# A change to a kernel

A Trainium2 kernel in raw Bass. Each change is traced through the code before it is run; then its result is given, and at the end why.

## The inputs

From the reference program:

~~~python
D_MODEL = 1024
BATCH = 1
SEQ = 256
DEPTH = 1
GRID_W = 64
CTX_LEN = 256
NH_M = 4
DQK_M = D_MODEL // 8
DV_M = D_MODEL // 4
MLSTM_CHUNK = 128
NH_D = 8
DH_D = D_MODEL // 16
Q_BLOCK = 128
ROPE_BASE = 10000.0
N_EXPERTS = 32
TOP_K = 4
D_FF = D_MODEL
SWIGLU_LIMIT = 7.0
SWIGLU_ALPHA = 1.702
EXPERT_BLOCK = 128
NORM_EPS = 1e-6
SPLIT_SIZES = (NH_M * DQK_M, NH_M * DQK_M, NH_M * DV_M, 4 * NH_M, NH_M * DV_M,
               NH_D * 2 * DH_D, NH_D * 2 * DH_D, NH_D * 2 * DH_D, D_MODEL, D_MODEL)
IN_COLS = sum(SPLIT_SIZES)
DEPTH_2 = 2
N_META = 16
BLOCK = 128
PAD = BLOCK - N_META
D_RNN = D_MODEL
LRU_BLOCKS = 8
LRU_BS = D_RNN // LRU_BLOCKS
LRU_C = 8.0
CONV_A = 4
N_Q_HEADS = 16
N_KV_HEADS = 2
HEAD_DIM = 64
Q_PER_KV = N_Q_HEADS // N_KV_HEADS
WINDOW = 128
Q_DIM = N_Q_HEADS * HEAD_DIM
KV_DIM = N_KV_HEADS * HEAD_DIM
EVEN_IN = 2 * D_RNN + Q_DIM + 2 * KV_DIM
EVEN_MIX = D_RNN + Q_DIM
D_SSM = 2 * D_MODEL
SSD_HEADDIM = 64
SSD_HEADS = D_SSM // SSD_HEADDIM
def setup_inputs(seed=0):
    out = dict(first_inputs(seed))
    for name, value in second_inputs(seed + 1).items():
        if name != "x":
            out[name + "_2"] = value
    return out
def setup_inputs(seed=0):
    import zlib
    import numpy as np
    out = dict(_drawn_inputs(seed))
    spreads = {}
    factors = {'mlstm_norm_g': 15.088,
     'diff_norm_g': 9.536,
     'router_b': 3.156,
     'exp_b1': 8.0,
     'exp_b2': 37.553,
     'l0_lru_b_a_2': 40.372,
     'l0_lru_b_x_2': 8.0,
     'l0_ffn_conv_b_2': 5.439,
     'l1_ssm_conv_b_2': 7.747,
     'l1_ffn_conv_b_2': 8.0,
     'norm2_g': 2.673}
    for name, (base, spread) in spreads.items():
        noise = np.random.default_rng([zlib.crc32(name.encode()), seed]).standard_normal(out[name].shape)
        drawn = base * np.exp(spread * noise) if base else spread * noise
        out[name] = jnp.asarray(drawn.astype(out[name].dtype))
    for name, factor in factors.items():
        out[name] = (out[name] * factor).astype(out[name].dtype)
    return out
~~~

## The kernel

This version passes the check below. Parts that the changes do not touch are left out, as marked.

~~~python
import math
from contextlib import ExitStack
import concourse.bass as bass
from concourse import mybir
import numpy as np
F32 = mybir.dt.float32
I32 = mybir.dt.int32
U32 = mybir.dt.uint32
ALU = mybir.AluOpType
ACT = mybir.ActivationFunctionType
AX_X = mybir.AxisListType.X
P = 128
D = 1024
KT = D // P
T = 256
# ... lines 16 to 226 left out
def lay_out(i):
# ... lines 228 to 236 left out
    out = {
# ... lines 238 to 242 left out
        "w_merge": np.concatenate([units(ga), units(gb), np.stack(merge, axis=1).reshape(8, P, -1)]),
        "w_out": units(i["w_out"][0]),
# ... lines 245 to 266 left out
        self.eng, self.sem, self.n = eng, sem, 0
# ... lines 268 to 273 left out
        self.eng, self.sem, self.i, self.per, self.n = eng, sem, i, per, 0
# ... lines 275 to 282 left out
        self.unit = self.tile = self.out = self.norm = 0
def program(nc, dram, out):
    with ExitStack() as ctx:
        def sb(name, shape, dt=F32):
            return ctx.enter_context(nc.sbuf_tensor(name, shape, dt))
        sems = {}
        def sem(name):
            if name not in sems:
                sems[name] = ctx.enter_context(nc.semaphore(name))
            return sems[name]
        ring = sb("ring", [P, R, UW])
        par = sb("par", [P, NPARAM])
        con = sb("con", [P, NCONST])
        mod = sb("mod", [P, 48, 2])
        hT = sb("hT", [P, KT, L])
        arena = sb("arena", [P, ARENA])
        small = sb("small", [P, 512])
        bank = ctx.enter_context(nc.psum_tensor("bank", [P, 8, 512], F32))
        xT = hT[:, :, META:L]
        class Place:
            at, top = 0, 0
        def take(*shape, at=None):
            n = int(np.prod(shape))
            a = Place.at if at is None else at
            if at is None:
                Place.at += n
            Place.top = max(Place.top, a + n)
            assert a + n <= ARENA, (a + n, ARENA)
            v = arena[:, a:a + n]
            if len(shape) == 2:
                v = v.rearrange("p (a b) -> p a b", a=shape[0])
            if len(shape) == 3:
                v = v.rearrange("p (a b c) -> p a b c", a=shape[0], b=shape[1])
            return v
        def prm(name, a=0, n=1):
            at = PARAM[name][0] + a
            return par[:, at:at + n]
        def cst(name, a=0, n=None):
            at, size = CONST[name]
            return con[:, at + a:at + a + (size if n is None else n)]
        ident, ones = cst("ident"), cst("ones")
        def units_of(name, first, last):
            return [(dram[name][n], UW) for n in range(first, last)]
# ... lines 326 to 334 stand in the diff
        for name in ("w_l0", "w_l0o", "w_up0", "w_down0", "w_l1", "w_l1o", "w_up1", "w_down1"):
            tail += [(dram[name][n], dram[name].shape[2]) for n in range(dram[name].shape[0])]
        TAIL0 = MOE0
        spare = [9216, 15360, 17408, 19456, 21504, 26624, 28672]
        late = 11264
        ES = len(spare) + R + 1
        order, released, used = [], [], 0
        for n in range(NI + 1):
            if n < NI:
                e, groups, first, last = ITEMS[n]
                if first:
                    order += [(e, k) for k in range(KT)]
                if last:
                    released += [(e, k, "expert_used", used + k + 1) for k in range(KT - 1)]
                    released.append((e, KT - 1, "w1_group", groups[-1] + 1))
                    used += KT - 1
            if n > 0:
                e, groups, first, last = ITEMS[n - 1]
                if first:
                    order += [(e, KT + j) for j in range(4)]
                if last:
                    released += [(e, KT + j, "expert_used", used + j + 1) for j in range(3)]
                    released.append((e, KT + 3, "w2_item", n))
                    used += 3
        order = [(0, j) for j in range(EU)] + [unit for unit in order if unit[0]]
        assert len(order) == len(released) == NE * EU
        slot_of, fill_of, fills, last_use = {}, {}, [0] * ES, [None] * ES
        for n, unit in enumerate(order):
            s = n if n < ES else slot_of[released[n - ES][0:2]]
            fills[s] += 1
            slot_of[unit], fill_of[unit] = s, fills[s]
        for e, j, name, count in released:
            last_use[slot_of[e, j]] = (name, count)
        def slot(s):
            if s == ES - 1:
                return arena[:, late:late + UW]
            return arena[:, spare[s]:spare[s] + UW] if s < len(spare) else ring[:, s - len(spare), :]
        def slot_filled(pe, at):
            u = at.unit
            pe.wait_ge(sem(f"filled{u % R}"), 16 * (u // R + 1))
            return u % R
        def out_bank(pe, at):
            b = at.out % NL
# ... lines 378 to 387 left out
                eng.wait_ge(sem("tile_done"), at.tile)
# ... lines 389 to 411 left out
                    mm.then_inc(sem("tile_done") if c == 0 else sem("unit_used"), 1)
# ... lines 413 to 423 left out
                    mm.then_inc(sem("tile_done") if t < tiles - 1 else sem("unit_used"), 1)
                    if behind is not None:
                        behind(unit * tiles + t)
                at.unit += 1
        def project_deep(pe, at, parts, kt, rhs, n, outs=KT, first=None, done=None, a=0):
            for out in range(outs):
                o = out_bank(pe, at)
                for part in range(parts):
                    s = slot_filled(pe, at)
                    for k in range(kt):
                        if out == 0 and first is not None:
                            first(part * kt + k)
                        mm = pe.matmul(o[:, a:n], ring[:, s, k * P:(k + 1) * P], rhs(part * kt + k),
                                       start=(part == 0 and k == 0), stop=(part == parts - 1 and k == kt - 1))
                    mm.then_inc(sem("unit_used"), 1)
                    at.unit += 1
                if done is not None:
                    done(out)
        def x_turns(u):
            return (2 * u - 2, 2 * u - 1) if 1 <= u <= 6 else ()
        NB_NORM = 5
        def norm_squares(act, src, dst, tiles=KT):
            for k in range(tiles):
                act.activation(dst(k), src(k), ACT.Square).then_inc(sem("squares"), 1)
        def norm_sums(pe, at, sq, n, tiles=KT):
            for k in range(tiles):
                pe.wait_ge(sem("squares"), at.norm + k + 1)
                mm = pe.matmul(bank[:, NB_NORM, 0:n], ones, sq(k), start=(k == 0), stop=(k == tiles - 1))
            at.norm += tiles
            mm.then_inc(sem("norm_sum"), 1)
        def norm_root(act, at, dst, n, width, a=0):
            at.norm += 1
            act.wait_ge(sem("norm_sum"), at.norm)
            act.activation(dst, bank[:, NB_NORM, a:n], ACT.Sqrt, bias=cst("eps"), scale=1.0 / width)\
               .then_inc(sem("norm_root"), 1)
        def norm_inverse(dve, at, chain, rs):
            at.norm += 1
            dve.wait_ge(sem("norm_root"), at.norm)
            chain(dve.reciprocal(rs, rs))
        def arrive(eng):
            eng.drain().then_inc(sem("phase"), 1)
        def phase(eng, n):
            arrive(eng)
            eng.wait_ge(sem("phase"), 4 * n)
        def more_barrier(eng, n):
# ... lines 469 to 475 stand in the diff
        u = take(KT, 2 * T)
        qm = take(4, T)
        km = take(4, 2 * T)
        vm_at = Place.at
        vm = take(4, D)
        og = take(KT, T)
        qd = take(NH_D, T)
        kd = take(NH_D, 2 * T)
        vd = take(4, D)
        aout = take(KT, T)
        work = Place.at
        ctxT = qd
        sq = vd
        bout = take(KT, T, at=vm_at)
        rs = small[:, :]
        tmp = small[:, :].rearrange("p (a b) -> p a b", a=2)
        crow = take(2, 2, T)
        rows = Place.at
        grow = take(2, 2, 2 * T)
        brow = take(2, 2 * T)
        arow = take(2, 2 * T)
        mrow = take(2, 2 * T)
        E2 = take(2, 4, T, at=rows)
        PM = take(2, 4, T, at=rows + 2048)
        emt = take(2, T, at=rows + 4096)
        dinv = take(T, at=rows + 4608)
        dabs = take(T, at=rows + 4864)
        cact = sb("cact", [P, 2 * KT, 16])
        ctmp = sb("ctmp", [P, 2 * KT])
        A1 = sb("A1", [P, 2, KT])
        A2 = sb("A2", [P, KT])
        rsc = sb("rsc", [P, TT])
        rconst = sb("rconst", [P, NE])
        gtok = sb("gtok", [P, 4, 16])
        gt1 = sb("gt1", [P, 4, 16])
        gt2 = sb("gt2", [P, 4, 16])
        gt3 = sb("gt3", [P, 4, 16])
        acol = sb("acol", [P, 2, 4, 4])
        lamc = sb("lamc", [P, 8])
        dg = sb("dg", [P, KT])
        mx = sb("mx", [P, 4])
        nm = sb("nm", [P, 2, 4])
        den = sb("den", [P, 2, 4])
# ... lines 519 to 523 left out
        gb = og
# ... lines 525 to 635 left out
        def _(sp):
# ... lines 637 to 644 left out
            for n, (src, width) in enumerate(stream):
                fill(n, src, width)
            known = {0: 0}
            for n, (at, j) in enumerate(order):
# ... lines 649 to 655 left out
                elif s < len(spare):
                    sp.wait_ge(sem("phase"), 4 * 4)
# ... lines 658 to 692 left out
        def _(act):
# ... lines 694 to 698 left out
            for k in range(KT):
                act.activation(sq.rearrange("p a (b c) -> p (a b) c", c=512)[:, k, 0:T], xT[:, k, :], ACT.Square)
                act.activation(sq.rearrange("p a (b c) -> p (a b) c", c=512)[:, k, T:2 * T], ctxT[:, k, :],
                               ACT.Square).then_inc(sem("squares"), 1)
# ... lines 703 to 705 left out
            act.activation(ada[:, 0, :], bank[:, 6, :], ACT.Copy).then_inc(sem("ada_copied"), 1)
            at.unit = KT
            for j in range(2):
                for k in range(KT):
                    act.wait_ge(sem("u_scaled"), KT * j + k + 1)
                    act.activation(u[:, k, j * T:(j + 1) * T], u[:, k, j * T:(j + 1) * T], ACT.Identity,
                                   bias=mod[:, k, j:j + 1]).then_inc(sem("u_ready"), 1)
            def copy_tiles(n_units, dst, width, func=ACT.Copy):
                for n in range(2 * n_units):
                    o, free = tile_out(act, at, n % 2 == 1)
                    act.activation(dst(n), o[:, 0:width], func).then_inc(free, 1)
            def copy_tokens(n_units, dst):
                for n in range(n_units):
                    for t in range(4):
                        o, free = tile_out(act, at, t == 3)
                        act.activation(dst[:, t, n * 256:(n + 1) * 256], o[:, 0:256], ACT.Copy).then_inc(free, 1)
            copy_tiles(2, lambda n: qm[:, n, :], T)
            copy_tiles(2, lambda n: km[:, n, :], 2 * T)
            act.wait_ge(sem("gate_step"), 2)
            chain(act.activation(gt1[:, :, :], gtok[:, :, :], ACT.Abs))
            act.activation(gt1[:, :, :], gt1[:, :, :], ACT.Exp, scale=-1.0).then_inc(sem("gate_step"), 1)
            copy_tokens(4, vm)
            act.wait_ge(sem("gate_step"), 5)
            for d in range(2):
                for kind in range(2):
                    ins = act.activation(grow[0:4, d, kind, :], bank[0:4, 2 * d + kind, :], ACT.Copy)
            ins.then_inc(sem("gate_step"), 1)
            copy_tiles(4, lambda n: og[:, n, :], T, ACT.Sigmoid)
            copy_tiles(4, lambda n: qd[:, n, :], T)
            act.wait_ge(sem("gate_step"), 8)
            act.activation(acol[:, :, :, :], bank[:, 4, 0:32].rearrange("p (a b c) -> p a b c", a=2, b=4),
                           ACT.Copy).then_inc(sem("gate_step"), 1)
            copy_tiles(4, lambda n: kd[:, n, :], 2 * T)
            copy_tokens(4, vd)
            def decay(i):
                act.wait_ge(sem("arg_ready"), i + 1)
                if i >= 2:
                    act.wait_ge(sem("m_fin"), i - 1)
                act.activation(E2[:, i % 2, :, :], E2[:, i % 2, :, :], ACT.Exp)
                act.activation(emt[:, i % 2, :], bank[:, 2 + i % 2, T:2 * T], ACT.Exp).then_inc(sem("decay_ready"), 1)
            def gate_copy(n):
                free = tile_out(act, at, n % 2 == 1)[1]
                act.activation(u[:, n, T:2 * T] if n < 8 else gb[:, n - 8, :], gate_bank(n)[0], ACT.Copy).then_inc(free, 1)
            decay(0)
            for i in range(8):
                if i < 7:
# ... lines 752 to 759 stand in the diff
                    act.wait_ge(sem("unit_used"), at.unit)
                    act.activation(u[:, 6:8, T:2 * T], bank[:, 6, :].rearrange("p (a b) -> p a b", a=2), ACT.Copy)\
                       .then_inc(sem("ada_copied"), 1)
                act.wait_ge(sem("m_sums"), i + 1)
                act.activation(dabs, bank[:, 5, 0:T], ACT.Abs).then_inc(sem("dabs_ready"), 1)
# ... lines 765 to 780 stand in the diff
            for h in range(NH_D):
                if h >= 2:
                    act.wait_ge(sem("a_turned"), 2 * (h - 1))
                for j in range(4):
                    act.wait_ge(sem("negmax"), 4 * h + j + 1)
                    act.activation(PA[:, h % 2, j, :], bank[:, j, :], ACT.Exp, bias=nm[:, h % 2, j:j + 1],
# ... lines 787 to 794 stand in the diff
                                   bank[:, 4 + qt, :].rearrange("p (a b) -> p a b", a=4), ACT.Copy)\
                       .then_inc(sem("aT_ready"), 1)
            head_out(NH_D - 1)
            phase(act, 3)
            act.wait_ge(sem("bout_ready"), NH_D)
            norm_squares(act, lambda k: bout[:, k, :], lambda k: sq8[:, k, :])
            gate_copy(12)
            act.wait_ge(sem("head_sums"), 2)
            act.activation(rs8[:, :, :], bank[:, 0:4, :].rearrange("p a (b c) -> p (a b) c", c=T), ACT.Sqrt,
                           bias=cst("eps"), scale=1.0 / (2 * DH_D)).then_inc(sem("head_root"), 1)
            for n in range(13, 16):
                gate_copy(n)
            phase(act, 4)
            act.wait_ge(sem("bank_read0"), at.out // NL)
            act.wait_ge(sem("bank_read1"), at.out // NL)
            for n in range(8):
                act.activation(u[:, n, T:2 * T], u[:, n, T:2 * T], ACT.Sigmoid).then_inc(sem("gate_sig"), 1)
                act.activation(gb[:, n, :], gb[:, n, :], ACT.Sigmoid).then_inc(sem("gate_sig"), 1)
            for n in range(16):
                tile_skip(at, n % 2 == 1)
            def sqrt_table():
                act.activation(lamc[:, 6:7], cst("eps"), ACT.Sqrt)
            sqrt_table()
            act.wait_ge(sem("merged"), 1)
            for k in range(KT):
                tile_taken(act, at, k % 2 == 1)
                act.activation(sq2[:, k, :], xT[:, k, :], ACT.Square)
                act.activation(u2T[:, k, :], xT[:, k, :], ACT.Copy, scale=A2[:, k:k + 1]).then_inc(sem("squares"), 1)
            at.norm += 1
            act.wait_ge(sem("norm_sum"), at.norm)
            act.activation(rsc[:, :], bank[:, NB_NORM, 0:TT], ACT.Sqrt, bias=cst("eps"), scale=1.0 / D)\
               .then_inc(sem("norm_root"), 1)
            act.activation(lamc[:, 7:8], cst("eps"), ACT.Exp)
            act.wait_ge(sem("u2_turned"), 1)
            for t in range(TT):
                for b in range(2):
                    act.activation(u2tok[:, t, b * 512:(b + 1) * 512], bank[:, turn_bank(t, b), :], ACT.Copy)\
                       .then_inc(sem("u2tok_ready"), 1)
            for t in range(TT):
                act.wait_ge(sem("top_negated"), t + 1)
                act.activation(pg[:, t, 0:NE], lg[:, t, :], ACT.Exp, bias=ntop[:, t:t + 1])\
                   .then_inc(sem("gate_exps"), 1)
            for i, (ka, kb) in enumerate(LEAD_PARTS):
                act.wait_ge(sem("gathered"), i + 1)
# ... lines 839 to 843 left out
            act.activation(pgT[0:2 * NE, :], bank[0:2 * NE, 6, 0:T], ACT.Copy).then_inc(sem("pgT_ready"), 1)
# ... lines 845 to 853 left out
            def gates_turned(q):
# ... lines 855 to 857 left out
                act.activation(sgT[:, q % 2, :], bank[:, 6 if q == QUADS - 1 else 7, 0:T], ACT.Copy)\
                   .then_inc(sem("sgT_ready"), 1)
            def results(n):
                act.wait_ge(sem("w2_item"), n + 1)
                for i, g in enumerate(ITEMS[n][1]):
# ... lines 863 to 868 left out
                    for q in range(4):
                        ins = act.activation(ys[j * GROUP:(j + 1) * GROUP, (g // QUAD) % 2, q * 256:(q + 1) * 256],
                                             bank[q * GROUP:(q + 1) * GROUP, b, col:col + 256], ACT.Copy)
# ... lines 872 to 877 left out
            def hidden(g):
# ... lines 879 to 881 left out
                act.activation(ht[:, g % 2, :], bank[:, hidden_bank(g), :], ACT.Copy).then_inc(sem("ht_ready"), 1)
# ... lines 883 to 885 left out
            for n in range(NI + 2):
                before = ITEMS[n - 1][1] if 1 <= n <= NI else []
                quad, chunk = quad_due(n), chunk_due(n)
                if n == 1:
                    act.wait_ge(sem("bias_step"), 1)
                    act.activation(b1P[:, :, :], bank[:, 7, :].rearrange("p (a b) -> p a b", a=2 * KT), ACT.Copy)\
# ... lines 892 to 914 left out
            with act.If(most > 0):
                more_barrier(act, 1)
                with act.Fori(0, MORE) as b:
                    with act.Fori(0, NE) as r:
# ... lines 919 to 926 left out
                        act.activation(sgT[0:2 * GROUP, 0, :], bank[0:2 * GROUP, 6, 0:T], ACT.Copy).then_inc(sem("sgT_ready"), 1)
                        act.wait_ge(sem("more_used"), i * EU + (R + KT))
                        for g in range(2):
                            act.activation(ht[:, g, :], bank[:, 4 + g, :], ACT.Copy).then_inc(sem("ht_ready"), 1)
# ... lines 931 to 934 left out
                        for g in range(2):
                            for q in range(4):
                                ins = act.activation(ys[g * GROUP:(g + 1) * GROUP, 0, q * 256:(q + 1) * 256],
                                                     bank[q * GROUP:(q + 1) * GROUP, 4, g * 256:(g + 1) * 256], ACT.Copy)
# ... lines 939 to 943 left out
            for k in range(KT):
                act.wait_ge(sem("x2_ready"), k + 1)
                act.activation(sq2[:, k, :], xT[:, k, :], ACT.Square).then_inc(sem("squares"), 1)
# ... lines 947 to 949 left out
            def pre_tiles(g, a=0):
                for k in range(KT):
                    act.wait_ge(sem("h_ready"), at.h + k + 1)
                    act.activation(ym[:, k, a:], hT[:, k, a:], ACT.Copy, scale=prm(g, k)).then_inc(sem("ug_ready"), 1)
                    act.activation(sqb[:, k, a:], hT[:, k, a:], ACT.Square).then_inc(sem("squares"), 1)
                at.h += KT
                norm_root(act, at, rsb[:, a:], L, D, a)
            def result_tiles(parts, g, a=0):
                sqrt_table()
                for k in range(KT):
# ... lines 960 to 962 left out
                    act.activation(sqb[:, k, a:], o[:, a:L], ACT.Square).then_inc(sem("squares"), 1)
                    act.activation(ym[:, k, a:], o[:, a:L], ACT.Copy, scale=prm(g, k)).then_inc(free, 1)
                norm_root(act, at, rsb[:, a:], L, D, a)
            def ffn(n, a=0, a2=0):
                pre_tiles(f"f{n}_pre", a)
                for j in range(FT):
                    if j >= 2:
                        act.wait_ge(sem("ffn_conv"), at.ffn + j - 1)
                    for c in range(2):
                        if j == 0:
                            tile_skip(at, c == 1)
                        else:
                            o, free = tile_out(act, at, c == 1)
                            act.activation(up[:, j % 2, c, 2 + a:], o[:, a:L], ACT.Copy).then_inc(free, 1)
# ... lines 977 to 994 left out
            for n in range(8):
                if n < 2:
                    tile_skip(at, n % 2 == 1)
                else:
                    o, free = tile_out(act, at, n % 2 == 1)
                    act.activation(xr[:, n, 3:], o[:, 0:L], ACT.Copy).then_inc(free, 1)
                if n >= 3:
                    lru_sigmoids(n - 3)
            def gate_tile(n):
                o, free = tile_out(act, at, n % 2 == 1)
                act.activation(ga[:, n, :], o[:, 0:L], ACT.Copy).then_inc(free, 1)
            for n in range(3):
                gate_tile(n)
# ... lines 1008 to 1012 left out
            gate_tile(3)
# ... lines 1014 to 1016 left out
            for n in range(4, 8):
                gate_tile(n)
            act.wait_ge(sem("bank_read0"), at.out // 2)
# ... lines 1020 to 1023 left out
            act.activation(k0[:, :], o[:, 0:L], ACT.Copy).then_inc(free, 1)
# ... lines 1025 to 1027 left out
            act.activation(v0[:, 0:2, :], o[:, 0:2 * P].rearrange("p (a b) -> p a b", a=2), ACT.Copy)
            act.activation(v0[0:META, 2, :], o[0:META, 2 * P:3 * P], ACT.Copy).then_inc(free, 1)
# ... lines 1030 to 1037 left out
            def swa_copy(i):
# ... lines 1039 to 1041 left out
                if i < HEADS2:
                    act.activation(pt[:, i % 4, :], bank[:, 3 + i % 2, 0:3 * P], ACT.Copy).then_inc(sem("pt_ready"), 1)
                else:
                    act.activation(pt[:, i % 4, 0:2 * P], bank[:, 3 + i % 2, 0:2 * P], ACT.Copy)
                    act.activation(pt[0:META, i % 4, 2 * P:3 * P], bank[0:META, 3 + i % 2, 2 * P:3 * P], ACT.Copy)\
                       .then_inc(sem("pt_ready"), 1)
            def swa_result(n):
                act.wait_ge(sem("swa_pv"), n + 1)
                if n < 8:
                    act.activation(mix[:, 8 + n, 0:T], bank[:, 5, 0:T], ACT.Copy).then_inc(sem("swa_result"), 1)
                else:
                    act.activation(mix[:, 8:16, T:L], bank[:, 5, 0:P].rearrange("p (j t) -> p j t", j=8), ACT.Copy)\
                       .then_inc(sem("swa_result"), 1)
            for j in range(10):
# ... lines 1056 to 1058 left out
                if j < 8:
                    o, free = tile_out(act, at, j % 2 == 1)
                    act.activation(q0[:, j, 0:T], o[:, 0:T], ACT.Copy)
                    act.activation(q_end[:, j, :], o[:, T:L], ACT.Copy).then_inc(free, 1)
# ... lines 1063 to 1084 left out
            act.activation(csr[64:64 + SH, :], bank[64:64 + SH, 4, 0:L], ACT.Copy)
            for c, (t0, n) in enumerate(TOK):
                act.activation(csc[0:n, c, :], bank[0:n, 2, c * 64:c * 64 + SH], ACT.Copy, scale=-1.0)
                if c < 2:
                    act.activation(csp[:, 1 - c, :], bank[:, 2, c * 64:c * 64 + SH], ACT.Copy)
                ins = act.activation(dtc[0:n, c, :], bank[0:n, 2, c * 64 + SH:c * 64 + 2 * SH], ACT.Copy)
# ... lines 1091 to 1096 left out
            for n in range(CT):
# ... lines 1098 to 1100 left out
                act.activation(xp[:, n % 4, 3:], o[:, 0:L], ACT.Copy).then_inc(free, 1)
# ... lines 1102 to 1105 left out
            phase(act, 5)
            def ssm_square(n):
                act.wait_ge(sem("ssm_gated"), n + 1)
                act.activation(xb[:, n, LATE:], zs[:, n, LATE:], ACT.Square).then_inc(sem("squares"), 1)
# ... lines 1110 to 1129 left out
        def _(dve):
            at = Count()
            chain = Chain(dve, sem("dve_chain"))
# ... lines 1133 to 1191 left out
                                            ALU.add, ALU.min)
                ins.then_inc(sem("arg_ready"), 1)
            def weights(i):
                dve.wait_ge(sem("decay_ready"), i + 1)
                mask = cst("mask", (i % 2) * 512, 512).rearrange("p (a b) -> p a b", a=2)
                chain(dve.tensor_tensor(E2[:, i % 2, 0:2, :], E2[:, i % 2, 0:2, :], mask, ALU.mult))
                if i >= 2:
                    dve.wait_ge(sem("m_sums"), i - 1)
                for b in range(2):
                    ins = dve.scalar_tensor_tensor(
                        out=PM[:, i % 2, 2 * b:2 * b + 2, :], in0=bank[:, b, :].rearrange("p (a b) -> p a b", a=2),
                        scalar=P ** -0.5, in1=E2[:, i % 2, 2 * b:2 * b + 2, :], op0=ALU.mult, op1=ALU.mult)
                ins.then_inc(sem("m_weights"), 1)
            def divide(i):
                h, d = i // 2, i % 2
                dve.wait_ge(sem("dabs_ready"), i + 1)
                chain(dve.tensor_tensor(dinv, dabs, emt[:, i % 2, :], ALU.max))
                chain(dve.reciprocal(dinv, dinv))
                for j in range(2):
                    dst = aout[:, 2 * h + j, :] if d == 0 else tmp[:, j, :]
                    ins = dve.tensor_tensor(dst, bank[:, 4, j * T:(j + 1) * T], dinv, ALU.mult)
                ins.then_inc(sem("m_fin"), 1)
                dve.wait_ge(sem("m_fin"), i + 1)
                if d == 1:
                    chain(dve.tensor_tensor(aout[:, 2 * h:2 * h + 2, :], aout[:, 2 * h:2 * h + 2, :], tmp, ALU.add))
            for n in range(2 * NH_D):
                x = qd[:, n, :] if n < NH_D else kd[:, n - NH_D, lat]
                dve.wait_ge(sem("rotated"), n + 1)
                dve.tensor_tensor(tmp[:, 0, :], bank[:, 2 + n % 2, 0:T], cst("sin"), ALU.mult)\
                   .then_inc(sem("rot_read"), 1)
                chain(dve.tensor_tensor(x, x, cst("cos"), ALU.mult))
                dve.wait_ge(sem("rot_read"), n + 1)
                chain(dve.tensor_tensor(x, x, tmp[:, 0, :], ALU.add))
            dve.wait_ge(sem("gate_step"), 9)
            decay_args(0)
            for i in range(8):
                if i < 7:
                    decay_args(i + 1)
                weights(i)
                if i > 0:
                    divide(i - 1)
            divide(7)
            phase(dve, 1)
# ... lines 1235 to 1240 stand in the diff
                                           in1=prm("norm2_g", 0, 8), op0=ALU.add, op1=ALU.mult))
            dve.wait_ge(sem("head_root"), 1)
            chain(dve.reciprocal(rs8[:, 0:4, :], rs8[:, 0:4, :]))
            for k in range(KT):
# ... lines 1245 to 1251 stand in the diff
            chain(dve.tensor_scalar(lamc[:, 5:6], lamc[:, 4:5], -LAM_INIT, None, ALU.add))
            for h in range(NH_D):
                for j in range(4):
                    dve.wait_ge(sem("scores"), 4 * h + j + 1)
                    chain(dve.reduce_max(mx[:, j:j + 1], bank[:, j, :], AX_X))
                    dve.tensor_scalar(nm[:, h % 2, j:j + 1], mx[:, j:j + 1], -DH_D ** -0.5, None, ALU.mult)\
                       .then_inc(sem("negmax"), 1)
                dve.wait_ge(sem("probs"), 4 * h + 4)
                chain(dve.reciprocal(rden[:, :], den[:, h % 2, :]))
                chain(dve.tensor_scalar(rden[:, 1:4:2], rden[:, 1:4:2], lamc[:, 5:6], None, ALU.mult))
                for qt in range(2):
                    chain(dve.tensor_scalar(PA[:, h % 2, 2 * qt, :], PA[:, h % 2, 2 * qt, :], rden[:, 2 * qt:2 * qt + 1], None, ALU.mult))
                    dve.scalar_tensor_tensor(out=PA[:, h % 2, 2 * qt, :], in0=PA[:, h % 2, 2 * qt + 1, :],
                                             scalar=rden[:, 2 * qt + 1:2 * qt + 2], in1=PA[:, h % 2, 2 * qt, :],
                                             op0=ALU.mult, op1=ALU.add).then_inc(sem("a_ready"), 1)
            phase(dve, 3)
            dve.wait_ge(sem("head_root"), 2)
            for k in range(KT):
                chain(dve.reciprocal(rs8[:, k, :], rs8[:, k, :]))
                dve.scalar_tensor_tensor(out=bout[:, k, :], in0=bout[:, k, :], scalar=dg[:, k:k + 1],
                                         in1=rs8[:, k, :], op0=ALU.mult, op1=ALU.mult).then_inc(sem("bout_normed"), 1)
            phase(dve, 4)
            at.unit, at.tile, at.out = MERGE0
            for p in range(4):
                for branch in range(2):
                    for c in range(2):
                        n = 2 * p + c
                        dve.wait_ge(sem("gate_sig"), 2 * n + branch + 1)
                        o, free = tile_out(dve, at, c == 1)
                        y = y1[:, n, :]
                        if branch == 0:
                            dve.tensor_tensor(y, o[:, 0:T], u[:, n, T:2 * T], ALU.mult).then_inc(free, 1)
                        else:
                            dve.tensor_tensor(tmg, o[:, 0:T], gb[:, n, :], ALU.mult).then_inc(free, 1)
                            dve.wait_ge(free, (at.out + 1) // NL)
                            chain(dve.tensor_tensor(y, y, tmg, ALU.add))
            dve.wait_ge(sem("route_const"), 1)
            chain(dve.tensor_tensor(rconst[:, :], bank[:, 4, 0:NE], prm("router_b", 0, NE), ALU.add))
            dve.drain().then_inc(sem("merged"), 1)
            for k in range(8):
                o, free = tile_out(dve, at, k % 2 == 1)
                dve.scalar_tensor_tensor(out=xT[:, k, :], in0=o[:, 0:T], scalar=mod[:, 16 + k, 0:1], in1=xT[:, k, :],
                                         op0=ALU.mult, op1=ALU.add).then_inc(free, 1)
# ... lines 1295 to 1635 left out
            phase(dve, 5)
# ... lines 1637 to 1690 left out
        def _(pool):
# ... lines 1692 to 1697 left out
            phase(pool, 1)
            for n in range(2, 5):
                phase(pool, n)
# ... lines 1701 to 1716 left out
            def add_squares(step, done, a=0):
                for k in range(1, KT - 1):
                    pool.wait_ge(sem("squares"), done + k + 1)
# ... lines 1720 to 1724 left out
            phase(pool, 5)
# ... lines 1726 to 1731 left out
        def _(pe):
# ... lines 1733 to 1741 left out
            def ada_turn(row, b):
                for c in range(4):
                    mm = pe.transpose(bank[:, b, c * P:(c + 1) * P], row(c), ident)
                mm.then_inc(sem("ada_turned"), 1)
            pe.wait_ge(sem("c_ready"), 1)
            squares = sq.rearrange("p a (b c) -> p (a b) c", c=512)
            for n in range(KT):
# ... lines 1749 to 1751 left out
                for k in (2 * n - 4, 2 * n - 3) if 2 <= n <= 5 else ():
                    pe.wait_ge(sem("squares"), k + 1)
                    mm = pe.matmul(bank[:, NB_NORM, :], ones, squares[:, k, :], start=(k == 0), stop=(k == KT - 1))
# ... lines 1755 to 1758 left out
            ada_turn(lambda c: ada[:, 0, c * P:(c + 1) * P], 7)
# ... lines 1760 to 1780 left out
                        mm = pe.transpose(bank[0:4, 2 * d + kind, t * P:(t + 1) * P], gtok[:, t, c:c + 4], ident)
            mm.then_inc(sem("gate_step"), 1)
            project(pe, at, 4, u_lat, T)
            project(pe, at, 4, u_lat, T)
            pe.wait_ge(sem("gate_step"), 7)
            for d in range(2):
                for c in range(4):
                    mm = pe.transpose(bank[:, 4, (4 * d + c) * 4:(4 * d + c) * 4 + 4],
                                      arow[0:4, d, c * P:(c + 1) * P], cst("ident")[0:4, 0:4])
            mm.then_inc(sem("gate_step"), 1)
            project(pe, at, 4, u_all, 2 * T)
            def rotate(n):
                x = qd[:, n, :] if n < NH_D else kd[:, n - NH_D, lat]
                if n >= 2:
                    pe.wait_ge(sem("rot_read"), n - 1)
                pe.matmul(bank[:, 2 + n % 2, 0:T], cst("perm"), x, start=True, stop=True).then_inc(sem("rotated"), 1)
            project_tokens(pe, at, 4, u_tok, 4, behind=rotate)
            pe.wait_ge(sem("rot_read"), 2 * NH_D)
            pe.wait_ge(sem("bank_read0"), at.out // 2)
            pe.wait_ge(sem("bank_read1"), at.out // 2)
            def m_scores(h):
                for c in range(4):
                    pe.matmul(bank[:, c // 2, (c % 2) * T:(c % 2 + 1) * T], km[:, h, c * P:(c + 1) * P], qm[:, h, :],
                              start=True, stop=True)
            def m_rows(i):
                h, d = i // 2, i % 2
                if i >= 2:
                    pe.wait_ge(sem("decay_ready"), i - 1)
                pe.matmul(bank[:, 2 + i % 2, :], cst("ident", h, 1).to_broadcast([P, P]), crow[:, d, :, :],
                          start=True, stop=True).then_inc(sem("m_rows"), 1)
            def gate_tile(n):
                s = slot_filled(pe, at)
                o, alone = gate_bank(n)
                last = at.out - 1 if alone else at.out - 2
                pe.wait_ge(sem(f"bank_read{last % NL}"), last // NL + 1)
                at.out += 1
                for k in range(KT):
                    mm = pe.matmul(o, ring[:, s, k * 256 + n % 2 * P:k * 256 + (n % 2 + 1) * P], u_lat(k),
                                   start=(k == 0), stop=(k == KT - 1))
                mm.then_inc(sem("tile_done") if n % 2 == 0 else sem("unit_used"), 1)
                at.unit += n % 2
            m_scores(0)
            m_rows(0)
            for i in range(8):
# ... lines 1825 to 1837 stand in the diff
                    m_scores(h + 1)
                if i >= 1:
                    pe.wait_ge(sem("m_fin"), i)
                for j in range(2):
                    for c in range(4):
                        pe.matmul(bank[:, 4, j * T:(j + 1) * T], vm[:, c, h * DV_M + j * P:h * DV_M + (j + 1) * P],
                                  PM[:, i % 2, c, :], start=(c == 0), stop=(c == 3))
# ... lines 1845 to 1851 stand in the diff
                mm = pe.matmul(bank[:, h // 2, (h % 2) * T:(h % 2 + 1) * T], ones, sq8[:, k, :],
                               start=(k % 2 == 0), stop=(k % 2 == 1))
            at.norm += KT
            mm.then_inc(sem("head_sums"), 1)
            pe.wait_ge(sem("ada_copied"), 3)
            ada_turn(lambda c: u[:, 6 + c // 2, T + c % 2 * P:T + (c % 2 + 1) * P], 2)
            ada_turn(lambda c: ada[:, 1, c * P:(c + 1) * P], 3)
# ... lines 1859 to 1865 stand in the diff
            def d_scores(h):
                for qt in range(2):
                    if h >= 1:
                        pe.wait_ge(sem("probs"), 4 * h + 2 * qt - 2)
                    for m in range(2):
                        pe.matmul(bank[:, 2 * qt + m, :], qd[64 * m:64 * m + 64, h, qt * P:(qt + 1) * P],
                                  kd[64 * m:64 * m + 64, h, :], start=True, stop=True).then_inc(sem("scores"), 1)
            d_scores(0)
# ... lines 1874 to 1881 stand in the diff
                        pe.wait_ge(sem("aT_ready"), 2 * h + qt - 1)
                    for c in range(4):
                        mm = pe.transpose(bank[:, 4 + qt, c * P:(c + 1) * P], PA[:, h % 2, 2 * qt, c * P:(c + 1) * P], ident)
                    mm.then_inc(sem("a_turned"), 1)
                pe.wait_ge(sem("aT_ready"), 2 * h + 2)
                if h >= 1:
                    pe.wait_ge(sem("bout_ready"), h)
                for c in range(4):
                    mm = pe.matmul(bank[:, 6, 0:T], vd[:, c, h * P:(h + 1) * P], aT[:, c, :],
                                   start=(c == 0), stop=(c == 3))
                mm.then_inc(sem("d_out"), 1)
            arrive(pe)
            gate_tile(12)
            pe.wait_ge(sem("phase"), 4 * 3)
            for k in range(KT):
                pe.wait_ge(sem("squares"), at.norm + k + 1)
                mm = pe.matmul(bank[:, k // 2, (k % 2) * T:(k % 2 + 1) * T], ones, sq8[:, k, :], start=True, stop=True)
            at.norm += KT
            mm.then_inc(sem("head_sums"), 1)
            arrive(pe)
            for n in range(13, 16):
                gate_tile(n)
            for k in range(KT):
                mm = pe.matmul(bank[:, 4, 0:NE], mod[:, 24 + k, 0:1].to_broadcast([P, P]), wr[:, k, :],
                               start=(k == 0), stop=(k == KT - 1))
            mm.then_inc(sem("route_const"), 1)
            for p in range(4):
                project(pe, at, 1, lambda k: aout[:, k, :], T)
                project(pe, at, 1, lambda k: bout[:, k, :], T, first=lambda k: pe.wait_ge(sem("bout_normed"), k + 1))
            pe.wait_ge(sem("merged"), 1)
            def x_routed(k):
                pe.wait_ge(sem("squares"), at.norm + k + 1)
                for t in range(TT):
                    mm = pe.matmul(bank[:, NB_NORM, t:t + 1], sq2[:, k, t * P:(t + 1) * P], ones[:, 0:1],
                                   start=(k == 0 and t == 0), stop=(k == KT - 1), skip_group_check=True)
                if k == KT - 1:
                    mm.then_inc(sem("norm_sum"), 1)
                for t in range(TT):
                    mm = pe.matmul(bank[:, 4, t * NE:(t + 1) * NE], u2T[:, k, t * P:(t + 1) * P], wr[:, k, :],
                                   start=(k == 0 and t == 0), stop=(k == KT - 1), skip_group_check=True)
                if k == KT - 1:
                    mm.then_inc(sem("route_step"), 1)
                for t in range(TT):
# ... lines 1925 to 2168 left out
            def row_sum(k):
                pe.wait_ge(sem("squares"), at.norm + k + 1)
# ... lines 2171 to 2175 left out
            def result_sum(out):
                if out == KT - 1:
# ... lines 2178 to 2181 left out
                    pe.wait_ge(sem("squares"), at.norm + KT)
# ... lines 2183 to 2198 left out
                    mm.then_inc(sem("tile_done") if c == 0 else sem("unit_used"), 1)
# ... lines 2200 to 2229 left out
            mm.then_inc(sem("tile_done"), 1)
# ... lines 2231 to 2243 left out
                mm.then_inc(sem("tile_done") if j % 2 == 0 else sem("unit_used"), 1)
# ... lines 2245 to 2332 left out
            phase(pe, 5)
# ... lines 2334 to 2361 left out
            def group_sum(n):
                pe.wait_ge(sem("squares"), at.norm + n + 1)
# ... lines 2364 to 2409 left out
        chain(dve.scalar_tensor_tensor(out=q, in0=q, scalar=1.0 / n, in1=e, op0=ALU.add, op1=ALU.mult))
    chain(dve.scalar_tensor_tensor(out=q, in0=q, scalar=1.0, in1=s, op0=ALU.add, op1=ALU.mult))
# ... lines 2412 to 2424 left out
~~~

## The check

Each version is built for the chip and then run in the instruction-level simulator with its race detector on. The run must end, and the outputs must be finite and agree with the reference within bounds. A version can fail by a data race, a semaphore race, a deadlock, NaN or inf, wrong values, a read of memory that it has not written, or a refusal by the build. The simulator fills memory that was never written with NaN and refuses most reads of bytes that still belong to an earlier tile. The race detector takes semaphore waits and drains, with what follows from them, as order. Queue order serves between TensorE's matmuls and transposes, except in the row-tile case below; on another engine it does not order a compute instruction's write after an earlier compute instruction's read, whatever the distance. It also counts as data races, when nothing orders them, two engines on one PSUM bank and 32-partition quadrant, reads included; two matmuls from different row tiles of one tiling mode into one bank and quadrant; and two Pool instructions in which different Q7 cores both read or both write the same 16 partitions, the cores being counted from each operand's start partition. A wait on an engine's compute instruction covers its earlier compute instructions. Most reads of SBUF or PSUM bytes last written under another tensor's name are refused, padding included.

## Change 1, to the kernel above

~~~diff
--- before.py
+++ after.py
@@ -326,9 +326,9 @@
         stream = units_of("w_ada", 0, KT) + units_of("w_proj", 0, 24)
         for i in range(8):
             stream += units_of("w_ada", KT + 2 * i, KT + 2 * i + 2)
-            if i in (0, 2, 4):
+            if i % 2 == 0:
                 stream += units_of("w_merge", i // 2, i // 2 + 1)
-        stream += units_of("w_merge", 3, 16) + units_of("w_out", 0, 4)
+        stream += units_of("w_merge", 4, 16) + units_of("w_out", 0, 4)
         MOE0 = len(stream)
         EU = 12
         tail = []
@@ -469,7 +469,7 @@
             eng.drain().then_inc(sem("more_phase"), 1)
             eng.wait_ge(sem("more_phase"), 3 * n)
         def gate_bank(n):
-            alone = n < 6 or 10 <= n <= 13
+            alone = n < 10 or n in (12, 13)
             return bank[:, 7 if alone or n % 2 else 6, 0:T], alone
         lat = slice(0, T)
         ada = take(2, 512, at=KT * 2 * T)
@@ -752,8 +752,7 @@
                     decay(i + 1)
                 if i % 2 == 0:
                     at.unit += 2
-                if i < 6:
-                    gate_copy(i)
+                gate_copy(i)
                 if i % 2 == 1:
                     at.unit += 2
                 if i == 3:
@@ -765,16 +764,16 @@
             phase(act, 1)
             act.activation(ada[:, 1, :], bank[:, 6, :], ACT.Copy).then_inc(sem("ada_copied"), 1)
             norm_squares(act, lambda k: aout[:, k, :], lambda k: sq8[:, k, :])
+            gate_copy(8)
             act.wait_ge(sem("head_sums"), 1)
             act.activation(rs8[:, 0:4, :], bank[:, 0:2, :].rearrange("p a (b c) -> p (a b) c", c=T), ACT.Sqrt,
                            bias=cst("eps"), scale=1.0 / DV_M).then_inc(sem("head_root"), 1)
             act.wait_ge(sem("lambda_step"), 2)
             act.activation(lamc[:, 2:4], bank[:, 4, 0:2], ACT.Exp).then_inc(sem("lambda_step"), 1)
-            gate_copy(6)
-            gate_copy(7)
+            gate_copy(9)
+            gate_copy(10)
             phase(act, 2)
-            gate_copy(8)
-            gate_copy(9)
+            gate_copy(11)
             def head_out(h):
                 act.wait_ge(sem("d_out"), h + 1)
                 act.activation(bout[:, h, :], bank[:, 6, 0:T], ACT.Copy).then_inc(sem("bout_ready"), 1)
@@ -787,8 +786,6 @@
                                    scale=DH_D ** -0.5, accum_out=den[:, h % 2, j:j + 1]).then_inc(sem("probs"), 1)
                 if h >= 1:
                     head_out(h - 1)
-                if h in (2, 5):
-                    gate_copy(10 + h // 4)
                 for qt in range(2):
                     act.wait_ge(sem("a_turned"), 2 * h + qt + 1)
                     act.activation(aT[:, :, qt * P:(qt + 1) * P],
@@ -1235,6 +1232,8 @@
             for j in range(2):
                 ins = dve.tensor_tensor(lamc[:, j:j + 1], prm("lam_p", 2 * j), prm("lam_p", 2 * j + 1), ALU.mult)
             ins.then_inc(sem("lambda_step"), 1)
+            dve.wait_ge(sem("squares"), 2 * KT)
+            chain(dve.tensor_tensor(aout[:, :, :], aout[:, :, :], og[:, :, :], ALU.mult))
             modulation(1, 2)
             modulation(2, 3)
             chain(dve.scalar_tensor_tensor(out=A2[:, :], in0=mod[:, 32:40, 0], scalar=1.0,
@@ -1245,7 +1244,6 @@
                 ins = dve.scalar_tensor_tensor(out=aout[:, k, :], in0=aout[:, k, :], scalar=prm("mnorm_g", k),
                                                in1=rs8[:, k // 2, :], op0=ALU.mult, op1=ALU.mult)
             chain(ins)
-            chain(dve.tensor_tensor(aout[:, :, :], aout[:, :, :], og[:, :, :], ALU.mult))
             phase(dve, 2)
             dve.wait_ge(sem("lambda_step"), 3)
             chain(dve.tensor_tensor(lamc[:, 4:5], lamc[:, 3:4], lamc[:, 2:3], ALU.subtract))
@@ -1825,13 +1823,13 @@
                 h = i // 2
                 if i < 7:
                     m_rows(i + 1)
-                if i % 2 == 1 and i < 6:
+                if i % 2 == 1:
                     gate_tile(i)
                 if i == 4:
                     pe.wait_ge(sem("ada_copied"), 2)
                 for n in (2 * i, 2 * i + 1):
                     ada_unit(n % KT, 6)
-                if i % 2 == 0 and i < 6:
+                if i % 2 == 0:
                     gate_tile(i)
                 pe.wait_ge(sem("m_weights"), i + 1)
                 if i % 2 == 1 and h < 3:
@@ -1845,7 +1843,9 @@
                 for c in range(4):
                     mm = pe.matmul(bank[:, 5, 0:T], ones, PM[:, i % 2, c, :], start=(c == 0), stop=(c == 3))
                 mm.then_inc(sem("m_sums"), 1)
-            phase(pe, 1)
+            arrive(pe)
+            gate_tile(8)
+            pe.wait_ge(sem("phase"), 4)
             for k in range(KT):
                 pe.wait_ge(sem("squares"), at.norm + k + 1)
                 h = k // 2
@@ -1859,7 +1859,7 @@
             pe.wait_ge(sem("lambda_step"), 1)
             pe.matmul(bank[:, 4, 0:2], ones, lamc[:, 0:2], start=True, stop=True).then_inc(sem("lambda_step"), 1)
             arrive(pe)
-            for n in range(6, 10):
+            for n in range(9, 12):
                 gate_tile(n)
             pe.wait_ge(sem("phase"), 4 * 2)
             pe.wait_ge(sem("lambda_step"), 3)
@@ -1874,8 +1874,6 @@
             for h in range(NH_D):
                 if h < NH_D - 1:
                     d_scores(h + 1)
-                if h in (2, 5):
-                    gate_tile(10 + h // 4)
                 for qt in range(2):
                     pe.wait_ge(sem("a_ready"), 2 * h + qt + 1)
                     if h >= 1:
~~~

### Trace

1. Hunks in the diff's order.
 - Stream: `w_merge` unit 3 moves up behind the `w_ada` pair of i = 6; the later run starts at 4.
 - `gate_bank`: tiles 0-9, 12 and 13 are "alone" in bank 7; 10, 11, 14 and 15 alternate between banks 6 and 7.
 - ACT loop: `gate_copy(i)` runs for i = 0..7, writing `u[:, i, T:2T]`.
 - ACT after phase 1: `gate_copy(8)` comes before the `head_sums` wait, 9 and 10 before phase 2, 11 after it. These write `gb[:, 0..3, :]`.
 - ACT heads: the copies of tiles 10 and 11 are removed.
 - DVE: `aout *= og` moves ahead of `modulation(1, 2)`, behind `wait_ge(sem("squares"), 2 * KT)`.
 - DVE: the old `aout *= og` after the norm scaling is removed.
 - PE loop: `gate_tile(i)` runs for every i.
 - PE: `phase(pe, 1)` is split into `arrive`, `gate_tile(8)` and the wait for 4.
 - PE: tiles 9-11 follow the second `arrive`; the tiles inside the head loop are removed.

2. Stream against PE order. At i = 6 the stream holds two ada units, then merge 3. PE runs two `ada_unit` calls, then `gate_tile(6)` on that unit. At i = 7 `gate_tile(7)` uses the same unit, does `at.unit += 1`, and two ada units follow. Trips 0, 1 and 2 have the same shape with merge 0 and 1. Tile 8 starts merge 4, and tile 15 ends merge 7. The total stays 16 merge units, so `MOE0` does not move.

3. ACT counts. At i = 6 `at.unit += 2` precedes `gate_copy(6)`, which is even and takes `tile_done`. At i = 7 `gate_copy(7)` takes `unit_used`, then `at.unit += 2`. PE increments `tile_done` for even tiles and `unit_used` for odd ones, so the counts agree as far as the callers show; the body of `tile_out` is left out.

4. Gate banks. Does tile 10 in bank 6 meet another user? Tile 9 is alone and waits for the read of tile 8. Tile 10 takes `last = at.out - 2`, the read of tile 8, and writes bank 6. The last earlier reader of bank 6 is ACT's `ada[:, 1, :]` copy, and PE passes `pe.wait_ge(sem("ada_copied"), 3)` before tile 10. Tile 11 in bank 7 waits for the read of tile 9, which was in bank 7. Tile 12 is alone and waits for the read of tile 11. The next use of bank 6 is head 0's `bank[:, 6, 0:T]`, after PE's wait for phase 8; `gate_copy(10)` comes before `phase(act, 2)`, whose drain covers it. The bank plan holds.

5. The split of phase 1. `gate_tile(8)` reads `u_lat` and the ring and writes bank 7, after the wait for the read of tile 7. The other banks are not touched before the wait for 4. ACT reads tile 8 after its own phase 1, and PE's arrival precedes tile 8, so no cycle forms here.

6. The moved DVE multiply. Before it, `squares` reaches 8 from the first norm and 16 from `norm_squares` over `aout`. The wait for `2 * KT` = 16 therefore orders the in-place write of `aout` after ACT's eight reads. The algebra also holds: sums come from unmultiplied `aout`, and scaling by `mnorm_g` and `rs8` commutes with the factor `og`, apart from rounding. The `aout` side is clean.

7. The `og` side of the same instruction. It reads all of `og[:, 0..7, :]`. The printed line `gb = og` makes the gate buffer the same bytes, and `gate_copy(n)` for n >= 8 writes `gb[:, n - 8, :]`. Question: is `gate_copy(8)`, writing `og[:, 0, :]`, ordered after that read?
 ACT order is `phase(act, 1)`, the `ada` copy, eight squares, `gate_copy(8)`. The copy's tile wait is satisfied by PE's `gate_tile(8)`, which PE issues after its arrival at phase 1 and before waiting for the phase. That tile depends on the ring, `u_lat` and the read of tile 7, none of them downstream of the DVE multiply.
 DVE's last event seen by ACT is its phase 1 arrival, before the multiply. `lambda_step` is also incremented by DVE before the multiply, and ACT waits for that only after `gate_copy(8)`. The multiply itself increments only through `chain`, DVE's own semaphore.
 In the other direction, the copy would have to precede the read, but DVE waits only for `squares` 16, whose last increment comes before the copy.

8. So ACT's write of `og[:, 0, :]` and DVE's read of it have no order in either direction. The earlier code had copies 8 and 9 after `phase(act, 2)` and the multiply before `phase(dve, 2)`, so that barrier ordered the pair. The Trainium skill's architecture page says engines run in parallel and synchronise only through semaphores, and that unsynchronised access to the same memory is a real hazard. The values would also suffer if the copy lands first: `aout` tile 0 would be multiplied by raw gate sums instead of the sigmoid.

9. Copies 9 and 10 write `og[:, 1:3, :]` before phase 2. They follow `lambda_step` 2, which PE raises after a wait for 1; DVE reached 1 before the multiply. Whether `modulation`, whose body is left out, gives PE anything is not visible; the finding does not need these.

10. `gate_copy(6)` and `gate_copy(7)`. At i = 3 ACT stores an ada row with `act.activation(u[:, 6:8, T:2 * T], bank[:, 6, :]...)`. After phase 1 and `ada_copied` 3, PE reads it back through `ada_turn(lambda c: u[:, 6 + c // 2, T + c % 2 * P:...], 2)`. The new copies at i = 6 and 7 write exactly `u[:, 6, T:2T]` and `u[:, 7, T:2T]` in between.
 Formerly these copies followed ACT's wait for `lambda_step` 2, which PE raises after both turns. Now the row is lost and gate sums are transposed into bank 2. The order is complete: `ada_copied` 2 is awaited by PE at i = 4, and tile 6 follows it; the phase then orders the PE reads. This is therefore no race but a certain wrong modulation vector.

11. The removed tiles in the heads loop. Tile 11 is copied after `phase(act, 2)`, and PE's next tile 12 waits for its read through `bank_read`. The head loop no longer uses bank 7, which adds no hazard.

12. Ranking. Two faults stand. The unordered pair on `og[:, 0, :]` between ACT's `gate_copy(8)` and DVE's moved multiply exists on every schedule and is reported by the race detector as the run reaches it, shortly after phase 1. The overwritten ada row is also certain, but shows only as finite wrong numbers when outputs are compared. The forecast is a data race first.

Verdict before the run: it fails with a data race (chance of passing: 2 in 100).

### Result

The version failed with a data race.

~~~text
RaceCondition: Single-core race (core 0)
READ(arena) without proper synchronization with prior op WRITE(arena) which is Activation instruction #149, but this READ is only synchronized with Activation instructions through #148.
Prior Instruction I-3415 : ACT Activation wait:S[tile_done]>=45 out=[dt.float32@arena_set+11264:[[31744, 128], [1, 256]]] in=[dt.float32@bank_set+3584:[[4096, 128], [1, 256]], 0, 1, 0] func=ActivationFunctionType.Copy  update:S[bank_read0]++1
Current Instruction I-6062 : DVE TensorTensor wait:S[squares]>=16 out=[dt.float32@arena_set+23552:[[31744, 128], [1, 2048]]] in=[dt.float32@arena_set+23552:[[31744, 128], [1, 2048]], dt.float32@arena_set+11264:[[31744, 128], [1, 2048]]] op=AluOpType.mult  update:S[dve_chain]++1
~~~

## Trying a fix

Steps 7 and 8: I-3415 is `gate_copy(8)` writing `arena` from 11264, `og[:, 0, :]`; I-6062 is the moved multiply over 2048 columns. Only `squares` orders them, so `gate_copy(8)` must wait for the multiply. Step 10's overwritten row needs another place too: `ada[:, 0, :]`.

~~~diff
--- before.py
+++ after.py
@@ -758,5 +758,5 @@
                 if i == 3:
                     act.wait_ge(sem("unit_used"), at.unit)
-                    act.activation(u[:, 6:8, T:2 * T], bank[:, 6, :].rearrange("p (a b) -> p a b", a=2), ACT.Copy)\
+                    act.activation(ada[:, 0, :], bank[:, 6, :], ACT.Copy)\
                        .then_inc(sem("ada_copied"), 1)
                 act.wait_ge(sem("m_sums"), i + 1)
@@ -765,4 +765,5 @@
             act.activation(ada[:, 1, :], bank[:, 6, :], ACT.Copy).then_inc(sem("ada_copied"), 1)
             norm_squares(act, lambda k: aout[:, k, :], lambda k: sq8[:, k, :])
+            act.wait_ge(sem("og_read"), 1)
             gate_copy(8)
             act.wait_ge(sem("head_sums"), 1)
@@ -1234,5 +1235,6 @@
             ins.then_inc(sem("lambda_step"), 1)
             dve.wait_ge(sem("squares"), 2 * KT)
-            chain(dve.tensor_tensor(aout[:, :, :], aout[:, :, :], og[:, :, :], ALU.mult))
+            dve.tensor_tensor(aout[:, :, :], aout[:, :, :], og[:, :, :], ALU.mult).then_inc(sem("og_read"), 1)
+            dve.wait_ge(sem("og_read"), 1)
             modulation(1, 2)
             modulation(2, 3)
@@ -1855,5 +1857,5 @@
             mm.then_inc(sem("head_sums"), 1)
             pe.wait_ge(sem("ada_copied"), 3)
-            ada_turn(lambda c: u[:, 6 + c // 2, T + c % 2 * P:T + (c % 2 + 1) * P], 2)
+            ada_turn(lambda c: ada[:, 0, c * P:(c + 1) * P], 2)
             ada_turn(lambda c: ada[:, 1, c * P:(c + 1) * P], 3)
             pe.wait_ge(sem("lambda_step"), 1)
~~~

The multiply now signals `og_read`, which ACT awaits before all writes to `gb`; it needs only `squares` 16, already issued by ACT, so no cycle forms. `ada[:, 0, :]` covers `qm[:, 0:2, :]`, last read by `m_scores(1)` at i = 1, before the units that ACT awaits at i = 3. The remaining risk is a left-out user of those bytes or a left-out count; `ada[:, 1, :]` beside them already lives through the same turns, which makes a clash unlikely. Chance of passing: 86 in 100.

The patched version passed the check.

The run confirms that the patched version passes the simulator's check; it was not run on a chip. The patch cures both faults, and no run tested the `ada` hunks alone. "Only `squares` orders them" is false: `squares` 16 comes before both and orders neither against the other. `gate_copy(8)` gives up its overlap with the multiply. Moving it, with copies 9 and 10, behind `phase(act, 2)` would also order it, but undo that move.

## Why change 1 failed

The deciding rule is in the Trainium skill's architecture page: engines synchronise only through semaphores, and unsynchronised access to one memory is a real hazard. In the kernel before change 1, the multiply preceded `phase(dve, 2)` and the copy followed `phase(act, 2)`. A chip could be harmed: if the copy lands first, `aout` tile 0 is multiplied by raw gate sums instead of the sigmoid.

The trace in hindsight. Steps 7 and 8 decided it: they name the pair, with no order either way. Step 3 rested on the left-out `tile_out`, and step 9 left `modulation` open; neither carries the finding.

The result does not test step 10's second fault (not run alone). By the code it holds: `gate_copy(6)` and `gate_copy(7)` overwrite the ada row before PE turns it. The patched version does not have it, since the row is stored in and turned from `ada[:, 0, :]`.

To carry over. When a read of a buffer, or a write to it, also through an alias (`gb = og`), is moved, list the barrier that ordered the two and find a semaphore that orders them now. Check likewise that rows parked in a reused buffer are read before a write that the change moves earlier.
